# Scheduling changes in three stages: decay-row loads in the SSD groups, order of the averaging matmuls in combine, and PSUM banks of the early up-projection products

A Trainium2 kernel in Tile, reviewed for correctness before it was run.

## The reference

~~~python
import math
import jax, jax.numpy as jnp
from jax import lax
import numpy as np
D_MODEL = 1024
BATCH = 1
SEQ = 1024
DEPTH = 1
CONV_DIM = D_MODEL
CONV_KERNEL = 31
SSM_EXPAND = 2
SSM_DIM = SSM_EXPAND * D_MODEL
SSM_HEAD_DIM = 64
SSM_HEADS = SSM_DIM // SSM_HEAD_DIM
SSM_GROUPS = 4
SSM_STATE = 128
SSM_CONV = 4
SSM_CHUNK = 128
SSM_BC = 2 * SSM_GROUPS * SSM_STATE
FFN_DIM = 2816
FFN_CONV = 3
DN_ALPHA = (2 * DEPTH) ** 0.25
DN_BETA = (8 * DEPTH) ** -0.25
LN_EPS = 1e-5
RMS_EPS = 1e-5
IN_SIZES = (2 * CONV_DIM, SSM_DIM, SSM_DIM + SSM_BC, SSM_HEADS, D_MODEL, D_MODEL)
IN_DIM = sum(IN_SIZES)
kernel_name = "hybrid_conformer_ssd_deepnorm"
def layer_norm(x, g, b):
    xf = x.astype(jnp.float32)
    mu = jnp.mean(xf, axis=-1, keepdims=True)
    var = jnp.mean(jnp.square(xf - mu), axis=-1, keepdims=True)
    return ((xf - mu) * lax.rsqrt(var + LN_EPS) * g.astype(jnp.float32)
            + b.astype(jnp.float32)).astype(x.dtype)
def causal_dwconv(x, w, b):
    k = w.shape[0]
    y = lax.conv_general_dilated(
        x, w[:, None, :].astype(x.dtype), window_strides=(1,),
        padding=[(k - 1, 0)], dimension_numbers=("NWC", "WIO", "NWC"),
        feature_group_count=x.shape[-1])
    return y + b.astype(x.dtype)
def split_in(u):
    idx = [int(v) for v in np.cumsum(IN_SIZES)[:-1]]
    return jnp.split(u, idx, axis=-1)
def conformer_branch(u_glu, dw_w, dw_b, ln_g, ln_b, w_out):
    a, g = jnp.split(u_glu, 2, axis=-1)
    v = a * jax.nn.sigmoid(g)
    v = causal_dwconv(v, dw_w, dw_b)
    v = jax.nn.silu(layer_norm(v, ln_g, ln_b))
    return v @ w_out
def ssd_chunked(x, dt, a_head, bm, cm):
    b, t, h, p = x.shape
    g, n = bm.shape[2], bm.shape[3]
    r = h // g
    L = SSM_CHUNK
    c = t // L
    xs = (x * dt[..., None]).reshape(b, c, L, g, r, p)
    a = (dt * a_head).reshape(b, c, L, g, r).transpose(0, 1, 3, 4, 2)
    bc = bm.reshape(b, c, L, g, n)
    cc = cm.reshape(b, c, L, g, n)
    a_cs = jnp.cumsum(a, axis=-1)
    seg = a_cs[..., :, None] - a_cs[..., None, :]
    causal = jnp.tril(jnp.ones((L, L), dtype=bool))
    decay = jnp.where(causal, jnp.exp(jnp.where(causal, seg, 0.0)), 0.0)
    cb = jnp.einsum("bclgn,bcsgn->bcgls", cc, bc)
    y_diag = jnp.einsum("bcgrls,bcsgrp->bclgrp", cb[:, :, :, None] * decay, xs)
    decay_states = jnp.exp(a_cs[..., -1:] - a_cs)
    states = jnp.einsum("bclgn,bcgrl,bclgrp->bcgrpn", bc, decay_states, xs)
    chunk_decay = jnp.exp(a_cs[..., -1])
    def step(carry, inp):
        s_c, d_c = inp
        return d_c[..., None, None] * carry + s_c, carry
    init = jnp.zeros((b, g, r, p, n), states.dtype)
    _, prev = lax.scan(step, init, (jnp.moveaxis(states, 1, 0),
                                    jnp.moveaxis(chunk_decay, 1, 0)))
    prev = jnp.moveaxis(prev, 0, 1)
    y_off = jnp.einsum("bclgn,bcgrpn,bcgrl->bclgrp", cc, prev, jnp.exp(a_cs))
    return (y_diag + y_off).reshape(b, t, h, p)
def ssd_branch(z, xbc, dt_raw, conv_w, conv_b, dt_bias, a_log, d_skip, norm_w, w_out):
    bsz, t, _ = z.shape
    xbc = jax.nn.silu(causal_dwconv(xbc, conv_w, conv_b))
    gn = SSM_GROUPS * SSM_STATE
    xs = xbc[..., :SSM_DIM]
    bm = xbc[..., SSM_DIM:SSM_DIM + gn].reshape(bsz, t, SSM_GROUPS, SSM_STATE)
    cm = xbc[..., SSM_DIM + gn:].reshape(bsz, t, SSM_GROUPS, SSM_STATE)
    dt = jax.nn.softplus(dt_raw.astype(jnp.float32) + dt_bias.astype(jnp.float32))
    a_head = -jnp.exp(a_log.astype(jnp.float32))
    xh = xs.reshape(bsz, t, SSM_HEADS, SSM_HEAD_DIM).astype(jnp.float32)
    y = ssd_chunked(xh, dt, a_head, bm.astype(jnp.float32), cm.astype(jnp.float32))
    y = y + xh * d_skip.astype(jnp.float32)[:, None]
    yg = (y.reshape(bsz, t, SSM_DIM) * jax.nn.silu(z.astype(jnp.float32)))
    yg = yg.reshape(bsz, t, SSM_GROUPS, SSM_DIM // SSM_GROUPS)
    yg = yg * lax.rsqrt(jnp.mean(jnp.square(yg), axis=-1, keepdims=True) + RMS_EPS)
    yn = (yg.reshape(bsz, t, SSM_DIM) * norm_w.astype(jnp.float32)).astype(z.dtype)
    return yn @ w_out
def conv_ffn(h, w_up, dw_w, dw_b, w_down):
    u = causal_dwconv(h @ w_up, dw_w, dw_b)
    gate, val = jnp.split(u, 2, axis=-1)
    return (jax.nn.silu(gate) * val) @ w_down
def setup_inputs(seed: int = 0) -> dict:
    key = jax.random.key(seed)
    ks = jax.random.split(key, 32)
    f32 = jnp.float32
    nrm = lambda k, shape, s: (jax.random.normal(k, shape, f32) * s).astype(f32)
    gain = lambda k, shape: 1.0 + 0.05 * jax.random.normal(k, shape, f32)
    small = lambda k, shape: 0.02 * jax.random.normal(k, shape, f32)
    dt0 = jnp.exp(jax.random.uniform(ks[12], (DEPTH, SSM_HEADS), f32)
                  * (math.log(0.1) - math.log(0.001)) + math.log(0.001))
    return {
        "x": jax.random.normal(ks[0], (BATCH, SEQ, D_MODEL), f32),
        "ln_in_g": gain(ks[1], (D_MODEL,)),
        "ln_in_b": small(ks[2], (D_MODEL,)),
        "w_in": nrm(ks[3], (DEPTH, D_MODEL, IN_DIM), D_MODEL ** -0.5),
        "conv_dw_w": nrm(ks[4], (DEPTH, CONV_KERNEL, CONV_DIM), CONV_KERNEL ** -0.5),
        "conv_dw_b": small(ks[5], (DEPTH, CONV_DIM)),
        "conv_ln_g": gain(ks[6], (DEPTH, CONV_DIM)),
        "conv_ln_b": small(ks[7], (DEPTH, CONV_DIM)),
        "w_conv_out": nrm(ks[8], (DEPTH, CONV_DIM, D_MODEL), DN_BETA * CONV_DIM ** -0.5),
        "ssm_conv_w": nrm(ks[9], (DEPTH, SSM_CONV, SSM_DIM + SSM_BC), SSM_CONV ** -0.5),
        "ssm_conv_b": small(ks[10], (DEPTH, SSM_DIM + SSM_BC)),
        "ssm_dt_bias": dt0 + jnp.log(-jnp.expm1(-dt0)),
        "ssm_a_log": jnp.log(jax.random.uniform(ks[13], (DEPTH, SSM_HEADS), f32, 1.0, 16.0)),
        "ssm_d": gain(ks[14], (DEPTH, SSM_HEADS)),
        "ssm_norm_w": gain(ks[15], (DEPTH, SSM_DIM)),
        "w_ssm_out": nrm(ks[16], (DEPTH, SSM_DIM, D_MODEL), DN_BETA * SSM_DIM ** -0.5),
        "w_o": nrm(ks[17], (DEPTH, D_MODEL, D_MODEL), DN_BETA * D_MODEL ** -0.5),
        "ln1_g": gain(ks[18], (DEPTH, D_MODEL)),
        "ln1_b": small(ks[19], (DEPTH, D_MODEL)),
        "w_ffn_up": nrm(ks[20], (DEPTH, D_MODEL, 2 * FFN_DIM), DN_BETA * D_MODEL ** -0.5),
        "ffn_dw_w": nrm(ks[21], (DEPTH, FFN_CONV, 2 * FFN_DIM), FFN_CONV ** -0.5),
        "ffn_dw_b": small(ks[22], (DEPTH, 2 * FFN_DIM)),
        "w_ffn_down": nrm(ks[23], (DEPTH, FFN_DIM, D_MODEL), DN_BETA * FFN_DIM ** -0.5),
        "ln2_g": gain(ks[24], (DEPTH, D_MODEL)),
        "ln2_b": small(ks[25], (DEPTH, D_MODEL)),
    }
def reference(x, ln_in_g, ln_in_b, w_in, conv_dw_w, conv_dw_b, conv_ln_g, conv_ln_b,
              w_conv_out, ssm_conv_w, ssm_conv_b, ssm_dt_bias, ssm_a_log, ssm_d,
              ssm_norm_w, w_ssm_out, w_o, ln1_g, ln1_b, w_ffn_up, ffn_dw_w, ffn_dw_b,
              w_ffn_down, ln2_g, ln2_b):
    h = layer_norm(x, ln_in_g, ln_in_b)
    for l in range(DEPTH):
        u = h @ w_in[l]
        u_glu, z, xbc, dt_raw, gate_a, gate_b = split_in(u)
        y_a = conformer_branch(u_glu, conv_dw_w[l], conv_dw_b[l], conv_ln_g[l],
                               conv_ln_b[l], w_conv_out[l])
        y_b = ssd_branch(z, xbc, dt_raw, ssm_conv_w[l], ssm_conv_b[l], ssm_dt_bias[l],
                         ssm_a_log[l], ssm_d[l], ssm_norm_w[l], w_ssm_out[l])
        mix = (jax.nn.sigmoid(gate_a) * y_a + jax.nn.sigmoid(gate_b) * y_b) @ w_o[l]
        h = layer_norm(DN_ALPHA * h + mix, ln1_g[l], ln1_b[l])
        ffn = conv_ffn(h, w_ffn_up[l], ffn_dw_w[l], ffn_dw_b[l], w_ffn_down[l])
        h = layer_norm(DN_ALPHA * h + ffn, ln2_g[l], ln2_b[l])
    return h
_drawn_inputs = setup_inputs
def setup_inputs(seed=0):
    import zlib
    import numpy as np
    out = dict(_drawn_inputs(seed))
    spreads = {}
    factors = {'ln_in_b': 2.68,
     'conv_dw_b': 8.0,
     'conv_ln_g': 8.0,
     'conv_ln_b': 43.425,
     'ssm_conv_b': 8.0,
     'ssm_d': 8.0,
     'ssm_norm_w': 6.706,
     'ln1_b': 2.833,
     'ffn_dw_b': 8.0,
     'ln2_b': 2.812}
    for name, (base, spread) in spreads.items():
        noise = np.random.default_rng([zlib.crc32(name.encode()), seed]).standard_normal(out[name].shape)
        drawn = base * np.exp(spread * noise) if base else spread * noise
        out[name] = __import__('jax').numpy.asarray(drawn.astype(out[name].dtype))
    for name, factor in factors.items():
        out[name] = (out[name] * factor).astype(out[name].dtype)
    return out
~~~

## The kernel before

This version passed the check below.

Parts that the change does not touch are left out, as marked.

~~~python
from contextlib import ExitStack
import concourse.bass as bass
import concourse.tile as tile
from concourse import mybir
from concourse.masks import make_identity, make_lower_triangular, make_upper_triangular
from concourse._compat import with_exitstack
F32 = mybir.dt.float32
F32R = mybir.dt.float32r
AF = mybir.ActivationFunctionType
ALU = mybir.AluOpType
AX = mybir.AxisListType
PSUM = bass.MemoryType.PSUM
DRAM = bass.MemoryType.DRAM
P = 128
D = 1024
T = 1024
HALF = 512
KD = D // P
FF = 2816
NF = FF // P
KC = 31
LEAD = 8
HEADS = 32
GROUPS = 4
HP = 64
ALPHA = 2.0 ** 0.25
EPS = 1e-5
PC_DTB = 0
PC_CW = 1
PC_CB = PC_CW + 8 * KC
PC_LG = PC_CB + 8
PC_LB = PC_LG + 8
PC_SW = PC_LB + 8
PC_SB = PC_SW + 24 * 4
PC_FW = PC_SB + 24
PC_FB = PC_FW + 44 * 3
PC_N = PC_FB + 44
RW_ING, RW_INB, RW_1G, RW_1B, RW_2G, RW_2B = (i * D for i in range(6))
RW_AL = 6 * D
RW_N = RW_AL + HEADS
CT_A, CT_G, CT_X, CT_B, CT_C, CT_DT, CT_GA, CT_GB = 0, 8, 16, 32, 36, 40, 41, 49
CT_N = 57
# ... lines 43 to 57 left out
):
    nc = tc.nc
    V, A, G, TE, SY = nc.vector, nc.scalar, nc.gpsimd, nc.tensor, nc.sync
    def pool(name, bufs=1, **kw):
        return tc.tile_pool(name=name, bufs=bufs, reuse_waits="tile", **kw)
    const = ctx.enter_context(tc.tile_pool(name="const", bufs=1))
    big = ctx.enter_context(tc.tile_pool(name="big", bufs=2))
    wst = ctx.enter_context(tc.tile_pool(name="wst", bufs=3))
    wsp = ctx.enter_context(tc.tile_pool(name="wsp", bufs=3))
    dram = ctx.enter_context(tc.tile_pool(name="scr", bufs=1, space=DRAM))
    pacc = ctx.enter_context(tc.tile_pool(name="pacc", bufs=4, space=PSUM))
    psm = ctx.enter_context(tc.tile_pool(name="psm", bufs=4, space=PSUM))
    n_ps = [0]
    def bank(which):
        n_ps[0] += 1
        pl, tag = (pacc, "acc") if which else (psm, "sm")
        return pl.tile([P, 512], F32, tag=tag, name=f"{tag}{n_ps[0]}")
    ident = const.tile([P, P], F32, name="ident")
    make_identity(nc, ident)
    edge = ctx.enter_context(pool("edge", side="right"))
    edge.tile([P, 56], F32, name="edge")
    mean_stack = ExitStack()
    mean_w = mean_stack.enter_context(pool("mean", side="right")).tile([P, P], F32R, name="mean_w")
    state_stack = ExitStack()
    statep = state_stack.enter_context(pool("states", side="right"))
    upper = statep.tile([P, P], F32, name="upper")
    make_upper_triangular(nc, upper, 1.0, diag=True)
    later = statep.tile([P, P], F32, name="later")
    make_lower_triangular(nc, later, 1.0, diag=False)
    ones = statep.tile([P, P], F32, name="ones")
    V.memset(ones, 1.0)
    V.tensor_scalar_mul(mean_w, ones, 1.0 / D)
    eps = const.tile([P, 1], F32, name="eps")
    V.memset(eps, EPS)
    pc = const.tile([P, PC_N + 88], F32, name="pc")
    statep.tile([P, 48], F32, name="state_pad")
    a_log = statep.tile([P, HEADS], F32, name="a_log")
    nskip = statep.tile([P, 2, 16], F32, name="nskip")
    u_halo = statep.tile([P, 24, 3], F32, name="u_halo")
    G.memset(u_halo, 0.0)
    v_halo = statep.tile([P, 8, KC - 1], F32, name="v_halo")
    G.memset(v_halo, 0.0)
    states = [statep.tile([P, HALF], F32, name=f"state{g}") for g in range(GROUPS)]
    dts = [statep.tile([P, 4, HEADS], F32, name=n) for n in ("dtv", "wds")]
    edc = statep.tile([P, 2, 4, HEADS], F32, name="edc")
    cums = statep.tile([P, 4, HEADS], F32, name="cums")
    h_scr = [dram.tile([HALF, D], F32, name=f"h_scr{i}") for i in range(2)]
    h1_scr = dram.tile([T, D], F32, name="h1_scr")
    first_scr = [dram.tile([2, P, HALF], F32, name=f"first_scr{j}") for j in range(LEAD)]
    NK = NF // 2
    b11_scr = [dram.tile([P, HALF], F32, name=f"b11_scr{k}") for k in range(NK)]
    b2_scr, t32_scr, t41_scr = (
        [dram.tile([P, T], F32, name=f"{n}_scr{k}") for k in range(NK)] for n in ("b2", "t32", "t41")
    )
    c_scr = [dram.tile([8, P, HALF], F32, name=f"c_scr{i}") for i in range(2)]
    g_scr = [dram.tile([8, P, HALF], F32, name=f"g_scr{i}") for i in range(2)]
    e_scr = [dram.tile([HEADS, HALF], F32, name=f"e_scr{i}") for i in range(2)]
    cum_scr = [dram.tile([4, HEADS, P], F32, name=f"cum_scr{i}") for i in range(2)]
    r_scr = [dram.tile([GROUPS, HALF], F32, name=f"r_scr{i}") for i in range(2)]
    y_scr = [dram.tile([8, P, HALF], F32, name=f"y_scr{i}") for i in range(2)]
    def weights(src, name, pl=None, eng=None, bufs=None):
        with tc.high_priority(offset=4000):
            st = wst.tile([P, D], F32, tag="st", name=f"st_{name}")
            SY.dma_start(st, src)
            w = (pl or wsp).tile([P, 2, D], F32R, tag="w", bufs=bufs, name=f"w_{name}")
            A.copy(w[:, 0, :], st)
# ... lines 124 to 127 left out
    def raw_weights(ct, name):
        st = wst.tile([P, D], F32, tag="st", name=f"st_{name}")
        SY.dma_start(st, wcol[ct])
        return st
    def split_weights(st, name):
        w = wsp.tile([P, 2, D], F32R, tag="w", name=f"w_{name}")
# ... lines 134 to 138 left out
    def weights_side_by_side(st, name):
        w = wsp.tile([P, 2, D], F32R, tag="w", name=f"w_{name}")
# ... lines 141 to 145 left out
        return wv
    def big_tile(name):
        return big.tile([P, 2, KD, HALF], F32R, tag="big", name=name)
    def mm3(ps, wa, xa, start, stop, more=False):
        TE.matmul(ps, wa(0), xa(0), start=start, stop=False, skip_group_check=more)
        TE.matmul(ps, wa(0), xa(1), start=False, stop=False, skip_group_check=more)
        TE.matmul(ps, wa(1), xa(0), start=False, stop=stop, skip_group_check=more)
    def project(ps, w, xs):
        for k in range(KD):
            mm3(
                ps,
                lambda i: w[:, i, k * P : (k + 1) * P],
                lambda i: xs[:, i, k, :],
                k == 0,
                k == KD - 1,
            )
    def split_to(dst, j, src):
        A.copy(dst[:, 0, j, :], src)
        V.tensor_tensor(
            out=dst[:, 1, j, :], in0=src, in1=dst[:, 0, j, :].bitcast(F32), op=ALU.subtract
        )
    def transposed(src, q):
        pt = bank(0)
        for i in range(4):
            TE.transpose(
                pt[:, i * P : (i + 1) * P], src[:, (q + i) * P : (q + i + 1) * P], ident
            )
        return pt.rearrange("p (k t) -> p k t", k=4)
    def transpose_to(dst, src, t, k0, n):
        for q in range(0, n, 4):
            pv = transposed(src, q)
            hi = dst[:, 0, k0 + q : k0 + q + 4, t * P : (t + 1) * P]
            lo = dst[:, 1, k0 + q : k0 + q + 4, t * P : (t + 1) * P]
            A.copy(hi, pv)
            V.tensor_tensor(out=lo, in0=pv, in1=hi.bitcast(F32), op=ALU.subtract)
    def row(pl, start, n, name, tag=None):
        r = pl.tile([P, n], F32, tag=tag or name, name=name)
        SY.dma_start(r, prow[start : start + n].partition_broadcast(P))
        return r
    def ln_part(pl, t, st, q):
        V.bn_stats(out=st[:, q, :], in_=t[:, q * 512 : (q + 1) * 512])
    def ln_stats(pl, tiles, name, sts=None):
        n = len(tiles)
        mv = pl.tile([P, n, 2], F32, tag="ln_mv", bufs=2, name=f"mv_{name}")
        rs = pl.tile([P, n], F32, tag="ln_rs", bufs=2, name=f"rs_{name}")
        for i, t in enumerate(tiles):
            if sts:
                st = sts[i]
            else:
                st = pl.tile([P, 2, 6], F32, tag="ln_st", bufs=2, name=f"st_{name}{i}")
# ... lines 196 to 208 left out
    def ln_first():
        hT = big_tile("hT0")
        et = mybir.EngineType
        with pool("lnin0", side="right") as pl:
            xts, raw = [], []
            with tc.high_priority(offset=8000), tc.manual_schedule(
                engines={et.Activation, et.DVE, et.PE}
            ):
                A.activation(out=pl.tile([P, 1], F32, name="warm"), in_=eps, func=AF.Sqrt)
                for t in range(4):
                    xt = pl.tile([P, D], F32, tag="x", bufs=4, name=f"x0_{t}")
                    SY.dma_start(xt, x[t * P : (t + 1) * P, :])
                    xts.append(xt)
                    if t == 1:
                        gb = [row(pl, RW_ING, D, "in_g"), row(pl, RW_INB, D, "in_b")]
                    for ct in ((), (), (CT_DT, CT_B), (CT_C,))[t]:
                        raw.append(raw_weights(ct, f"first{ct}"))
                SY.dma_start(pc[:, :PC_N], pcol[:, :PC_N])
                SY.dma_start(a_log, prow[RW_AL : RW_AL + HEADS].partition_broadcast(P))
                SY.dma_start(nskip.rearrange("p i k -> p (i k)"), pcol[:, PC_N:])
                mvs = [pl.tile([P, 1, 2], F32, name=f"mv_in{t}") for t in range(4)]
                rss = [pl.tile([P, 1], F32, name=f"rs_in{t}") for t in range(4)]
                work = pl.tile([P, D], F32, name="ln_work")
                pts = {}
                def stats(t):
                    st = pl.tile([P, 2, 6], F32, name=f"st_in{t}")
# ... lines 235 to 238 left out
                def sums(t):
                    mean, var = mvs[t][:, 0, 0:1], mvs[t][:, 0, 1:2]
                    A.activation(out=work, in_=xts[t], func=AF.Identity, accum_out=var)
                    A.mul(mean, var, -1.0 / D)
                    A.activation(out=work, in_=xts[t], func=AF.Square, bias=mean, accum_out=var)
                    A.activation(out=rss[t], in_=var, func=AF.Sqrt, bias=eps, scale=1.0 / D)
                def norm(*ts):
                    for t in ts:
                        V.reciprocal(out=rss[t], in_=rss[t])
                        V.scalar_tensor_tensor(
                            out=xts[t], in0=xts[t], scalar=mvs[t][:, 0, 0:1], in1=gb[0],
                            op0=ALU.subtract if t < 2 else ALU.add, op1=ALU.mult,
                        )
                    for t in ts:
                        V.scalar_tensor_tensor(
                            out=xts[t], in0=xts[t], scalar=rss[t], in1=gb[1],
                            op0=ALU.mult, op1=ALU.add,
                        )
# ... lines 257 to 271 left out
                ws = []
                def columns(i, q, parts):
                    ts = slice(q * 256, (q + 1) * 256)
                    n = len(parts)
# ... lines 276 to 312 left out
    def ln_in():
        hT = big_tile("hT1")
        with pool("lnin1", side="right") as pl:
            xts = []
            with tc.high_priority(offset=6000):
                for t in range(4):
                    xt = pl.tile([P, D], F32, tag="x", bufs=4, name=f"x1_{t}")
# ... lines 320 to 328 left out
    def time_steps(pl, hh, ps):
        n2 = 2 * HEADS
        dtc = pl.tile([n2, HALF], F32, tag="yo", bufs=2, name=f"dtc{hh}")
# ... lines 332 to 339 left out
        work = pl.tile([P, 8 * P], F32, tag="m", bufs=2, name=f"sp{hh}")
# ... lines 341 to 376 left out
        eh = pl.tile([P, HALF], F32, tag="yo", bufs=2, name=f"sp_eh{hh}")[:, :P]
        cum = pl.tile([P, HALF], F32, tag="xsd", name=f"sp_cum{hh}")[:, :P]
# ... lines 379 to 387 left out
        for i, m in enumerate((later, ones)):
            TE.matmul(pe[:, i * n : (i + 1) * n], m, a, start=True, stop=True)
        ev = edc.rearrange("p i c h -> p (i c h)")
        A.activation(out=ev, in_=pe[:, : 2 * n], func=AF.Exp)
        V.tensor_mul(wds, dtv, edc[:, 0].rearrange("p c h -> p (c h)"))
    def column(hh, hT, ct):
        ps = bank(1)
        project(ps, weights(wcol[ct], f"c{hh}_{ct}"), hT)
        return ps
    def first_columns(hT):
        with tc.high_priority(offset=4000):
            wd = weights_side_by_side(raw_weights(CT_DT, "first_dt"), "first_dt")
        ws = [weights(wcol[ct], f"c1_{ct}") for ct in (CT_B, CT_C)]
        pss = [bank(1) for _ in range(3)]
        for j in range(2):
            for k in range(KD):
                TE.matmul(
                    pss[0][: 2 * HEADS],
                    wd[:, k, :],
# ... lines 407 to 410 left out
        for w, ps in zip(ws, pss[1:]):
            project(ps, w, hT)
        return pss
    def conv4(pl, hh, ps, j):
        u = pl.tile([P, HALF + 3], F32, tag="u", bufs=3, name=f"u{hh}_{j}")
        o = pl.tile([P, HALF], F32, tag="xbc", bufs=12, name=f"xbc{hh}_{j}")
# ... lines 417 to 433 left out
    def glu(pl, hh, hT, i):
        pa, pg = bank(1), bank(1)
        wa = weights(wcol[CT_A + i], f"ga{hh}_{i}")
        project(pa, wa, hT)
        wg = weights(wcol[CT_G + i], f"gg{hh}_{i}")
        project(pg, wg, hT)
        v = pl.tile([P, HALF + KC - 1], F32, tag="v", bufs=4, name=f"v{hh}_{i}")
        s = pl.tile([P, HALF], F32, tag="sig", name=f"sig{hh}_{i}")
        A.activation(out=s, in_=pg, func=AF.Sigmoid)
        A.copy(v[:, : KC - 1], v_halo[:, i, :])
        V.tensor_mul(v[:, KC - 1 :], pa, s)
# ... lines 445 to 447 left out
    def conv31(pl, hh, vs):
        accs = {}
        for i, v in vs:
            wc = PC_CW + i * KC
            c = pl.tile([P, HALF], F32, tag="c", bufs=2, name=f"c{hh}_{i}")
# ... lines 453 to 473 left out
    def z_gate(pl, hh, hT, g):
        zs = []
        for i in range(0, 4, 2):
            pss = [bank(1) for _ in range(2)]
            for k, ps in enumerate(pss):
                project(ps, weights(wz[4 * g + i + k], f"z{hh}_{g}_{i + k}"), hT)
            for k, ps in enumerate(pss):
                z = pl.tile([P, HALF], F32, tag="zs", bufs=5, name=f"zs{hh}_{g}_{i + k}")
                A.activation(out=z, in_=ps, func=AF.Silu)
                zs.append(z)
        return zs
    def ssd_group(pl, hh, g, xT, BT, CT, gate):
        S = states[g]
        h8 = slice(8 * g, 8 * g + 8)
        acc = pl.tile([P, 4, HALF], F32, tag="ys", name=f"ys{hh}_{g}")
        ev = e_scr[hh].rearrange("(g i j) t -> g j i t", j=2, i=4)
        for j in range(2):
            G.dma_start(acc[j * HP : (j + 1) * HP], ev[g, j].partition_broadcast(HP))
        def heads(t):
            return t.rearrange("p (h q) -> p h q", h=8)
        def per_head(t):
            return t.unsqueeze(2).to_broadcast([P, 8, HP])
        def by_tile(t):
            return t.rearrange("p (i t) -> p i t", i=4)
        for c in range(4):
            nm = f"{hh}_{g}_{c}"
            cs = slice(c * P, (c + 1) * P)
            first = hh == 0 and c == 0
            last = hh == 1 and c == 3
            px = bank(0)
            for i in range(4):
                TE.transpose(px[:, i * P : (i + 1) * P], xT[i][:, cs], ident)
            pb = bank(0)
            if not last:
                TE.transpose(pb[:, :P], BT[:, cs], ident)
            TE.matmul(pb[:, P : 2 * P], BT[:, cs], CT[:, cs], start=True, stop=True)
            if not last:
                bt = pl.tile([P, P], F32, tag="bt", name=f"bt{nm}")
                A.copy(bt, pb[:, :P])
            m = pl.tile([P, 8, P], F32, tag="m", bufs=2, name=f"m{nm}")
            mf = m.rearrange("p h l -> p (h l)")
            G.dma_start(
                mf, cum_scr[hh][c, h8].rearrange("h l -> (h l)").partition_broadcast(P)
            )
            for h in range(8):
                k = 8 * g + h
                A.activation(
                    out=m[:, h, :], in_=m[:, h, :], func=AF.Relu, scale=-1.0,
                    bias=cums[:, c, k : k + 1],
                )
            A.activation(out=mf, in_=mf, func=AF.Exp, scale=-1.0)
            cbm = pl.tile([P, P], F32, tag="cbm", name=f"cbm{nm}")
            V.tensor_mul(cbm, pb[:, P : 2 * P], upper)
            xs = pl.tile([P, HALF], F32, tag="xs", name=f"xs{nm}")
            V.tensor_tensor(
                out=heads(xs), in0=heads(px), in1=per_head(dts[0][:, c, h8]), op=ALU.mult
            )
            if not last:
                xsd = pl.tile([P, HALF], F32, tag="xsd", name=f"xsd{nm}")
# ... lines 533 to 536 left out
            if not first:
                po = bank(0)
                for i in range(4):
                    ts = slice(i * P, (i + 1) * P)
                    TE.matmul(po[:, ts], S[:, ts], CT[:, cs], start=True, stop=True)
                V.tensor_tensor(out=acc[:, :, cs], in0=by_tile(po), in1=acc[:, :, cs], op=ALU.mult)
            py = bank(0)
            for h in range(8):
                masked = TE.matmul(
                    py[h % 2 * HP : (h % 2 + 1) * HP, h // 2 * P : (h // 2 + 1) * P],
                    xs[:, h * HP : (h + 1) * HP],
# ... lines 548 to 551 left out
            if not last:
                pn = bank(0)
                with tc.issue_after(masked.ins):
                    TE.matmul(pn, bt, xsd, start=True, stop=True)
                if first:
                    V.tensor_copy(S, pn)
                else:
                    V.tensor_tensor(
                        out=heads(S), in0=heads(S), in1=per_head(edc[:, 1, c, h8]), op=ALU.mult
                    )
                    V.tensor_add(S, S, pn)
            if first:
                A.copy(acc[:, :, cs], by_tile(py))
            else:
                V.tensor_tensor(out=acc[:, :, cs], in0=acc[:, :, cs], in1=by_tile(py), op=ALU.add)
        zs = gate()
        ss = pl.tile([P, HALF], F32, tag="ss", name=f"ss{hh}_{g}")
        for i, y in enumerate(xT):
# ... lines 570 to 577 left out
            else:
                sq = pl.tile([P, HALF], F32, tag="yo", bufs=2, name=f"sq{hh}_{g}_{i}")
                A.activation(out=sq, in_=y, func=AF.Square)
                V.tensor_add(ss, ss, sq)
        def normed(yT):
            pm = bank(0)
            for c in range(4):
                TE.matmul(
                    pm[c * HEADS : (c + 1) * HEADS, :P],
                    ones[:, :HEADS],
                    ss[:, c * P : (c + 1) * P],
# ... lines 589 to 591 left out
            r = pl.tile([P, P], F32, tag="rr", name=f"rr{hh}_{g}")
            A.activation(out=r, in_=pm[:, :P], func=AF.Sqrt, bias=eps, scale=1.0 / HALF)
            V.reciprocal(out=r, in_=r)
            rd = r_scr[hh][g]
            G.dma_start(rd.rearrange("(c t) -> c t", c=4), r[::HEADS, :])
            G.dma_start(ss, rd.partition_broadcast(P))
            for i, y in enumerate(xT):
                k = 4 * g + i
# ... lines 600 to 602 left out
                )
                split_to(yT, (g % 2) * 4 + i, y)
        return normed
    def ssm_out_first(pl, hh, yT):
        for j in range(8):
            w = weights(wssm[j, 0], f"so{hh}_{j}")
            ps = bank(1)
            project(ps, w, yT)
            y = pl.tile([P, HALF], F32, tag="ya", bufs=2, name=f"ya{hh}_{j}")
            A.copy(y, ps)
            SY.dma_start(y_scr[hh][j], y)
    def mixers(hh, hT, pre):
        pre = pre or first_columns(hT)
        with pool(f"mixers{hh}") as pl:
            time_steps(pl, hh, pre[0])
            for g in range(GROUPS):
                BT = conv4(pl, hh, column(hh, hT, CT_B + g) if g else pre[1], 16 + g)
                CT = conv4(pl, hh, column(hh, hT, CT_C + g) if g else pre[2], 20 + g)
# ... lines 621 to 623 left out
                if g == 3:
                    ssm_out_first(pl, hh, yT)
                if g % 2:
                    yT = big_tile(f"yT{hh}_{g - 1}")
                if g:
                    done(yT)
                vs = [(i, glu(pl, hh, hT, i)) for i in (2 * g, 2 * g + 1)]
                done = ssd_group(pl, hh, g, xT, BT, CT, lambda: z_gate(pl, hh, hT, g))
                with tc.high_priority(offset=-1500):
                    conv31(pl, hh, vs)
            for j in range(8):
                pg = bank(1)
                project(pg, weights(wcol[CT_GA + j], f"gt{hh}_{j}"), hT)
                ga = pl.tile([P, HALF], F32, tag="ya", bufs=2, name=f"gt{hh}_{j}")
                A.activation(out=ga, in_=pg, func=AF.Sigmoid)
                SY.dma_start(g_scr[hh][j], ga)
                if j == 1:
                    done(yT)
        return yT
    def combine(hh, hT, yT):
        with pool(f"comb{hh}") as pl:
            mb, gates = [], {}
            def gate(j):
                pg = bank(1)
                project(pg, weights(wcol[CT_GB + j], f"gb{hh}_{j}"), hT)
                gb = pl.tile([P, HALF], F32, tag="gate", bufs=3, name=f"gb{hh}_{j}")
                A.activation(out=gb, in_=pg, func=AF.Sigmoid)
                gates[j] = gb
            gate(0)
            gate(1)
            for j in range(8):
                if 0 < j < 7:
                    gate(j + 1)
                gb = gates[j]
                ya = pl.tile([P, HALF], F32, tag="yb", bufs=2, name=f"yb{hh}_{j}")
                SY.dma_start(ya, y_scr[hh][j])
                ps = bank(1)
                project(ps, weights(wssm[j, 1], f"sp{hh}_{j}"), yT)
                m = pl.tile([P, HALF], F32, tag=f"mb{j}", name=f"mb{hh}_{j}")
                V.tensor_add(m, ya, ps)
                V.tensor_mul(m, m, gb)
                mb.append(m)
            with tc.high_priority(offset=300):
                cs = []
                for i in range(8):
                    c = pl.tile([P, HALF], F32, tag=f"c{i}", name=f"cc{hh}_{i}")
                    SY.dma_start(c, c_scr[hh][i])
                    cs.append(c)
                def temp(name, bufs=1):
                    return pl.tile([P, HALF], F32, tag=name, bufs=bufs, name=f"{name}_{hh}")
                def averaged(src, name):
                    parts = pl.tile([P, 2, HALF], F32R, tag="avg", name=f"avg{name}_{hh}")
                    A.copy(parts[:, 0], src)
                    V.tensor_tensor(
                        out=parts[:, 1], in0=src, in1=parts[:, 0].bitcast(F32), op=ALU.subtract
                    )
                    ps = bank(0)
                    for i in range(2):
                        TE.matmul(ps, mean_w, parts[:, i], start=i == 0, stop=i == 1)
                    return ps
                mean = temp("mean")
                G.tensor_add(mean, cs[0], cs[1])
                for c in cs[2:]:
                    G.tensor_add(mean, mean, c)
                pm = averaged(mean, "m")
                var = temp("var")
                for i, c in enumerate(cs):
                    V.tensor_tensor(out=c, in0=c, in1=pm, op=ALU.subtract)
                    if i == 0:
                        A.activation(out=var, in_=c, func=AF.Square)
                    else:
                        sq = pl.tile([P, HALF], F32, tag="sq", bufs=2, name=f"csq{hh}_{i}")
                        A.activation(out=sq, in_=c, func=AF.Square)
                        G.tensor_add(var, var, sq)
                pv = averaged(var, "v")
                A.activation(out=var, in_=pv, func=AF.Sqrt, bias=eps)
                V.reciprocal(out=var, in_=var)
                sT = pl.tile([P, 2, KD, HALF], F32R, tag="sT", name=f"sT{hh}")
                for i, c in enumerate(cs):
                    V.tensor_mul(c, c, var)
                    A.activation(
                        out=c,
# ... lines 706 to 712 left out
            for j in range(8):
                ga = pl.tile([P, HALF], F32, tag="gate", bufs=3, name=f"gl{hh}_{j}")
                SY.dma_start(ga, g_scr[hh][j])
                ps = bank(1)
                project(ps, weights(wconv[j], f"co{hh}_{j}"), sT)
                V.tensor_mul(ga, ga, ps)
                V.tensor_add(mb[j], mb[j], ga)
                split_to(mixT, j, mb[j])
        return mixT
    def out_proj(pl, rs, hh, mixT):
# ... lines 723 to 726 left out
        sts = [pl.tile([P, 2, 6], F32, name=f"st_o{hh}_{t}") for t in range(4)]
        for q in range(2):
            pss = [bank(1) for _ in range(4)]
            for kp in range(4):
                w = weights(wo[q, kp], f"wo{hh}_{q}_{kp}")
                for t in range(4):
                    for k in range(2):
                        mm3(
                            pss[t],
                            lambda i: mixT[:, i, 2 * kp + k, t * P : (t + 1) * P],
# ... lines 737 to 749 left out
    def out_proj_pairs(pl, rs, mixT, g, b, done):
        for t in range(4):
            SY.dma_start(rs[t], h_scr[1][t * P : (t + 1) * P, :])
        for pair in range(2):
            ts = (2 * pair, 2 * pair + 1)
            pss = {(t, q): bank(1) for t in ts for q in range(2)}
            for kp in range(4):
                for q in range(2):
                    w = weights(wo[q, kp], f"wo1_{pair}_{q}_{kp}")
                    for t in ts:
                        for k in range(2):
                            mm3(
                                pss[t, q],
                                lambda i: mixT[:, i, 2 * kp + k, t * P : (t + 1) * P],
# ... lines 764 to 777 left out
    def product(ps, w, xs, first):
        for k in range(4):
            mm3(
                ps,
                lambda i: w(i)[:, k * P : (k + 1) * P],
# ... lines 783 to 787 left out
    def split_pair(pl, src, name, n=D, bufs=None, tag="w"):
        w = pl.tile([P, 2, n], F32R, tag=tag, bufs=bufs, name=f"w_{name}")
        A.copy(w[:, 0, :], src)
        V.tensor_tensor(out=w[:, 1, :], in0=src, in1=w[:, 0, :].bitcast(F32), op=ALU.subtract)
        return w
    def ffn_blocks(tp, qp, mixT):
        g, b = row(tp, RW_1G, D, "ln1_g"), row(tp, RW_1B, D, "ln1_b")
        rows = [tp.tile([P, D], F32, tag="row", bufs=3, name=f"r{t}") for t in range(4)]
        for t in range(4):
            SY.dma_start(rows[t], h1_scr[t * P : (t + 1) * P, :])
        def by_channels(r):
            pv = []
            for q in range(2):
                pt = bank(0)
                for i in range(4):
                    c = (4 * q + i) * P
                    TE.transpose(pt[:, i * P : (i + 1) * P], r[:, c : c + P], ident)
                pv.append(pt.rearrange("p (k t) -> p k t", k=4))
            return pv
        def parts(dst, src):
            A.copy(dst(0), src)
            V.tensor_tensor(out=dst(1), in0=src, in1=dst(0).bitcast(F32), op=ALU.subtract)
        b1 = big_tile("h1b1")
        raw = tp.tile([P, KD, HALF], F32, name="h1raw")
        for t in range(4):
            ts = slice(t * P, (t + 1) * P)
            for q, pv in enumerate(by_channels(rows[t])):
                ks = slice(4 * q, 4 * q + 4)
                parts(lambda i: b1[:, i, ks, ts], pv)
                A.copy(raw[:, ks, ts], pv)
        sums = [qp.tile([P, 2, 4, HALF], F32R, name=f"h1s{i}") for i in (1, 2, 3)]
        rest = [tp.tile([P, D], F32, tag="row", bufs=3, name=f"r{4 + t}") for t in range(4)]
        b2, kept = [], []
        def block_sums(t):
            SY.dma_start(h1_scr[HALF + t * P : HALF + (t + 1) * P, :], rest[t])
            e = V if t == 3 else G
            ts = slice(t * P, (t + 1) * P)
            b12, b22 = by_channels(rest[t])
            t0, t1, t2 = (
                tp.tile([P, 4, P], F32, tag=f"ts{i}", bufs=n, name=f"ts{i}_{t}")
# ... lines 828 to 831 left out
            V.tensor_tensor(out=t0, in0=t0, in1=b22, op=ALU.subtract)
            parts(lambda i: sums[0][:, i, :, ts], b22)
            V.tensor_tensor(out=t2, in0=t0, in1=raw[:, 0:4, ts], op=ALU.subtract)
            parts(lambda i: sums[2][:, i, :, ts], t2)
            parts(lambda i: sums[1][:, i, :, ts], t1)
            e.tensor_tensor(out=t2, in0=raw[:, 4:8, ts], in1=t2, op=ALU.add)
            kept.append((ts, t0, t2))
            if t >= 2:
                if not b2:
                    b2.append(big_tile("h1b2"))
                for ks, t3, t4 in kept:
                    parts(lambda i: b2[0][:, i, 0:4, ks], t3)
                    parts(lambda i: b2[0][:, i, 4:8, ks], t4)
                kept.clear()
        out_proj_pairs(tp, rest, mixT, g, b, block_sums)
# ... lines 847 to 855 left out
    def up_first(upp, fp, bl, j):
        if j < LEAD - 1:
            t = weights(wup[2 * j], f"ue{j}")
            w = [t[:, i, :] for i in range(2)]
        else:
            with tc.high_priority(offset=4000):
                st = wst.tile([P, D], F32, tag="st", name=f"st_ue{j}")
                SY.dma_start(st, wup[2 * j])
                w = [upp.tile([P, D], F32R, tag="o", bufs=3, name=f"ue{i}_{j}") for i in range(2)]
                A.copy(w[0], st)
                V.tensor_tensor(out=w[1], in0=st, in1=w[0].bitcast(F32), op=ALU.subtract)
        ps = bank(1)
        for q, block in enumerate(("b11", "b21")):
            product(ps, lambda i: w[i][:, q * HALF : (q + 1) * HALF], bl[block], q == 0)
            f = fp.tile([P, HALF], F32, tag="first", bufs=2, name=f"first{q}_{j}")
            A.copy(f, ps)
            A.dma_start(first_scr[j][q], f)
    def up_weights(upp, j):
        with tc.high_priority(offset=2000):
            r1 = wst.tile([P, D], F32, tag="st", name=f"ra{j}")
            SY.dma_start(r1, wup[2 * j])
            if j:
                r2 = upp.tile([P, D], F32, tag="raw", bufs=3, name=f"rb{j}")
            else:
                r2 = wst.tile([P, D], F32, tag="st", name=f"rb{j}")
            SY.dma_start(r2, wup[2 * j + 1])
            a11, a12, a21, a22 = r1[:, :HALF], r1[:, HALF:], r2[:, :HALF], r2[:, HALF:]
            ue = None if j < LEAD else split_pair(wsp, r1, f"ue{j}")
            s3 = upp.tile([P, HALF], F32, tag="s3", name=f"s3_{j}")
            V.tensor_tensor(out=s3, in0=a11, in1=a21, op=ALU.add)
# ... lines 886 to 892 left out
    def up_pair(upp, us, bl, j, kept, ws):
        ue, w24, w10, w3 = ws or up_weights(upp, j)
        ug, uv = us[2 * j % 4], us[(2 * j + 1) % 4]
        s = upp.tile([P, HALF], F32, tag="s", bufs=3, name=f"s{j}")
        early, late = slice(2, 2 + HALF), slice(2 + HALF, 2 + T)
        ps, pz = bank(1), bank(0)
        def t2():
            product(ps, lambda i: w24[:, i, :HALF], bl["t2"], False)
            with tc.high_priority(offset=300):
                A.copy(s, ps)
        if ue:
            product(ps, lambda i: ue[:, i, :HALF], bl["b11"], True)
            with tc.high_priority(offset=300):
                A.copy(s, ps)
        else:
            with tc.high_priority(offset=2500):
                SY.dma_start(s, first_scr[j][0])
            with tc.high_priority(offset=300):
                A.copy(ps, s)
            SY.dma_start(ug[:, early], first_scr[j][1])
            t2()
        yield
        if ue:
            py = bank(1)
            product(py, lambda i: ue[:, i, HALF:], bl["b21"], True)
            with tc.high_priority(offset=300):
                V.tensor_tensor(out=ug[:, early], in0=s, in1=py, op=ALU.add)
            t2()
        product(pz, lambda i: w3[:, i], bl["t3"], True)
        product(ps, lambda i: w10[:, i, :HALF], bl["t1"], False)
        with tc.high_priority(offset=300):
            A.copy(uv[:, late], ps)
            V.tensor_tensor(out=uv[:, late], in0=pz, in1=uv[:, late], op=ALU.subtract)
        yield
        product(ps, lambda i: w24[:, i, HALF:], bl["b22"], False)
        A.copy(ug[:, late], ps)
        product(pz, lambda i: w10[:, i, HALF:], bl["t4"], False)
        V.tensor_tensor(out=uv[:, early], in0=pz, in1=s, op=ALU.subtract)
        os = []
        j = j // 2 + j % 2 * NK
        for jj, u in ((j, ug), (NF + j, uv)):
            o = upp.tile([P, T], F32, tag="o", bufs=3, name=f"fo{jj}")
# ... lines 935 to 971 left out
    def down(upp, dp):
        LAST, EARLY = 8, 5
        X, Y = [bank(1) for _ in range(4)], [bank(0) for _ in range(4)]
# ... lines 975 to 978 left out
        c4 = [dp.tile([P, HALF], F32, name=f"c4_{k}") for k in range(NK - 1)]
        c4.append(upp.tile([P, HALF], F32, tag="s3", name="c4_last"))
        rs = [rows[:, t * D : (t + 1) * D] for t in range(8)]
        sts = [dp.tile([P, 2, 6], F32, name=f"st_f{t}") for t in range(8)]
        E, L = slice(0, HALF), slice(HALF, D)
        gb = []
        def load_rows(p, w):
# ... lines 986 to 992 left out
            if p == 2:
                dp.tile([P, 32], F32, name="down_pad")
                for n, start in (("g", RW_2G), ("b", RW_2B)):
                    r = upp.tile([P, D], F32, tag="o", bufs=3, name=f"ln2_{n}")
# ... lines 997 to 1001 left out
        def raw(name):
# ... lines 1003 to 1005 left out
            return pl.tile([P, D], F32, tag=tag, bufs=3, name=f"{name}_{n_raw}")
        last = []
        def load(p, k):
# ... lines 1009 to 1019 left out
            with tc.high_priority(offset=4000):
# ... lines 1021 to 1055 left out
                else:
                    own = n_steps % 2 and n_steps > 2
                    w = (dp if own else wsp).tile(
# ... lines 1059 to 1079 left out
        def own(ps, r, cs, op):
            V.scalar_tensor_tensor(out=r[:, cs], in0=r[:, cs], scalar=ALPHA, in1=ps, op0=ALU.mult, op1=op)
        def more(ps, r, cs, op):
            V.tensor_tensor(out=r[:, cs], in0=r[:, cs], in1=ps, op=op)
        def one(t):
# ... lines 1085 to 1136 left out
    with pool("rows0") as pl:
        rs = [pl.tile([P, D], F32, name=f"r0_{t}") for t in range(4)]
# ... lines 1139 to 1150 left out
    us = [upp.tile([P, T + n], F32, name=f"u{i}") for i, n in enumerate((8, 8, 48))]
# ... lines 1152 to 1159 left out
    us.append(up.tile([P, T + 2], F32, name="u3"))
# ... lines 1161 to 1176 left out
_OUT = "out_0_dram"
# ... lines 1178 to 1243 left out
def kernel(**inputs):
# ... lines 1245 to 1248 left out
    args = [
        nc.dram_tensor(k, v.shape, mybir.dt.from_np(v.dtype), kind="ExternalInput").ap()
        for k, v in arrays.items()
    ]
    args.append(nc.dram_tensor(_OUT, (T, D), F32, kind="ExternalOutput").ap())
# ... lines 1254 to 1258 left out
~~~

## The change

The change removes stalls without altering the arithmetic. The decay-row load of a group's first chunk is issued before the two large loads into `acc`, so ScalarE can start on the mask sooner. In `combine`, the layer-norm averaging matmuls are queued behind chosen projection matmuls through `tc.issue_after`, so TensorE does not stand waiting for the statistics; `mm3` and `project` return their last matmul for this. In `up_first`, each of the two products takes its own accumulator bank, so the second need not wait for the first to be copied out.

~~~diff
--- before.py
+++ after.py
@@ -148,18 +148,19 @@
         return big.tile([P, 2, KD, HALF], F32R, tag="big", name=name)
     def mm3(ps, wa, xa, start, stop, more=False):
         TE.matmul(ps, wa(0), xa(0), start=start, stop=False, skip_group_check=more)
         TE.matmul(ps, wa(0), xa(1), start=False, stop=False, skip_group_check=more)
-        TE.matmul(ps, wa(1), xa(0), start=False, stop=stop, skip_group_check=more)
+        return TE.matmul(ps, wa(1), xa(0), start=False, stop=stop, skip_group_check=more)
     def project(ps, w, xs):
         for k in range(KD):
-            mm3(
+            end = mm3(
                 ps,
                 lambda i: w[:, i, k * P : (k + 1) * P],
                 lambda i: xs[:, i, k, :],
                 k == 0,
                 k == KD - 1,
             )
+        return end.ins
     def split_to(dst, j, src):
         A.copy(dst[:, 0, j, :], src)
         V.tensor_tensor(
             out=dst[:, 1, j, :], in0=src, in1=dst[:, 0, j, :].bitcast(F32), op=ALU.subtract
@@ -485,8 +486,16 @@
     def ssd_group(pl, hh, g, xT, BT, CT, gate):
         S = states[g]
         h8 = slice(8 * g, 8 * g + 8)
         acc = pl.tile([P, 4, HALF], F32, tag="ys", name=f"ys{hh}_{g}")
+        def mask_rows(c):
+            m = pl.tile([P, 8, P], F32, tag="m", bufs=2, name=f"m{hh}_{g}_{c}")
+            G.dma_start(
+                m.rearrange("p h l -> p (h l)"),
+                cum_scr[hh][c, h8].rearrange("h l -> (h l)").partition_broadcast(P),
+            )
+            return m
+        m0 = mask_rows(0)
         ev = e_scr[hh].rearrange("(g i j) t -> g j i t", j=2, i=4)
         for j in range(2):
             G.dma_start(acc[j * HP : (j + 1) * HP], ev[g, j].partition_broadcast(HP))
         def heads(t):
@@ -509,13 +518,10 @@
             TE.matmul(pb[:, P : 2 * P], BT[:, cs], CT[:, cs], start=True, stop=True)
             if not last:
                 bt = pl.tile([P, P], F32, tag="bt", name=f"bt{nm}")
                 A.copy(bt, pb[:, :P])
-            m = pl.tile([P, 8, P], F32, tag="m", bufs=2, name=f"m{nm}")
+            m = mask_rows(c) if c else m0
             mf = m.rearrange("p h l -> p (h l)")
-            G.dma_start(
-                mf, cum_scr[hh][c, h8].rearrange("h l -> (h l)").partition_broadcast(P)
-            )
             for h in range(8):
                 k = 8 * g + h
                 A.activation(
                     out=m[:, h, :], in_=m[:, h, :], func=AF.Relu, scale=-1.0,
@@ -641,12 +647,12 @@
                     done(yT)
         return yT
     def combine(hh, hT, yT):
         with pool(f"comb{hh}") as pl:
-            mb, gates = [], {}
+            mb, gates, ends = [], {}, {}
             def gate(j):
                 pg = bank(1)
-                project(pg, weights(wcol[CT_GB + j], f"gb{hh}_{j}"), hT)
+                ends["gb", j] = project(pg, weights(wcol[CT_GB + j], f"gb{hh}_{j}"), hT)
                 gb = pl.tile([P, HALF], F32, tag="gate", bufs=3, name=f"gb{hh}_{j}")
                 A.activation(out=gb, in_=pg, func=AF.Sigmoid)
                 gates[j] = gb
             gate(0)
@@ -657,9 +663,9 @@
                 gb = gates[j]
                 ya = pl.tile([P, HALF], F32, tag="yb", bufs=2, name=f"yb{hh}_{j}")
                 SY.dma_start(ya, y_scr[hh][j])
                 ps = bank(1)
-                project(ps, weights(wssm[j, 1], f"sp{hh}_{j}"), yT)
+                ends["sp", j] = project(ps, weights(wssm[j, 1], f"sp{hh}_{j}"), yT)
                 m = pl.tile([P, HALF], F32, tag=f"mb{j}", name=f"mb{hh}_{j}")
                 V.tensor_add(m, ya, ps)
                 V.tensor_mul(m, m, gb)
                 mb.append(m)
@@ -670,23 +676,24 @@
                     SY.dma_start(c, c_scr[hh][i])
                     cs.append(c)
                 def temp(name, bufs=1):
                     return pl.tile([P, HALF], F32, tag=name, bufs=bufs, name=f"{name}_{hh}")
-                def averaged(src, name):
+                def averaged(src, name, end):
                     parts = pl.tile([P, 2, HALF], F32R, tag="avg", name=f"avg{name}_{hh}")
                     A.copy(parts[:, 0], src)
                     V.tensor_tensor(
                         out=parts[:, 1], in0=src, in1=parts[:, 0].bitcast(F32), op=ALU.subtract
                     )
                     ps = bank(0)
-                    for i in range(2):
-                        TE.matmul(ps, mean_w, parts[:, i], start=i == 0, stop=i == 1)
+                    with tc.issue_after(end):
+                        for i in range(2):
+                            TE.matmul(ps, mean_w, parts[:, i], start=i == 0, stop=i == 1)
                     return ps
                 mean = temp("mean")
                 G.tensor_add(mean, cs[0], cs[1])
                 for c in cs[2:]:
                     G.tensor_add(mean, mean, c)
-                pm = averaged(mean, "m")
+                pm = averaged(mean, "m", ends[("sp", 2) if hh else ("gb", 3)])
                 var = temp("var")
                 for i, c in enumerate(cs):
                     V.tensor_tensor(out=c, in0=c, in1=pm, op=ALU.subtract)
                     if i == 0:
@@ -694,9 +701,9 @@
                     else:
                         sq = pl.tile([P, HALF], F32, tag="sq", bufs=2, name=f"csq{hh}_{i}")
                         A.activation(out=sq, in_=c, func=AF.Square)
                         G.tensor_add(var, var, sq)
-                pv = averaged(var, "v")
+                pv = averaged(var, "v", ends["gb", 5])
                 A.activation(out=var, in_=pv, func=AF.Sqrt, bias=eps)
                 V.reciprocal(out=var, in_=var)
                 sT = pl.tile([P, 2, KD, HALF], F32R, tag="sT", name=f"sT{hh}")
                 for i, c in enumerate(cs):
@@ -863,10 +870,10 @@
                 SY.dma_start(st, wup[2 * j])
                 w = [upp.tile([P, D], F32R, tag="o", bufs=3, name=f"ue{i}_{j}") for i in range(2)]
                 A.copy(w[0], st)
                 V.tensor_tensor(out=w[1], in0=st, in1=w[0].bitcast(F32), op=ALU.subtract)
-        ps = bank(1)
         for q, block in enumerate(("b11", "b21")):
+            ps = bank(1)
             product(ps, lambda i: w[i][:, q * HALF : (q + 1) * HALF], bl[block], q == 0)
             f = fp.tile([P, HALF], F32, tag="first", bufs=2, name=f"first{q}_{j}")
             A.copy(f, ps)
             A.dma_start(first_scr[j][q], f)
~~~

## The check

The check is the build for the chip, then a run in the instruction-level simulator with its race detector on. The run must end, and the outputs must be finite and agree with the reference within bounds. The ways it can end:

A. it passes
B. a data race: two accesses to the same memory (SBUF, PSUM or DRAM) that nothing orders, a PSUM bank conflict among them
C. a semaphore race: a wait that different increments can meet, or an increment or clear that is not ordered with a wait and can change what the wait sees
D. deadlock or hang: instructions wait on each other for ever, whether the build finds the cycle, the simulator stops, or the run times out
E. NaN or inf turns up in an output or on the way
F. wrong values: finite, but they differ from the reference by more than the check allows
G. a read of memory that was never written or still holds another tile's data, or an access out of bounds
H. the build refuses the kernel: no space, an operand or instruction that the hardware rules do not allow, or a check of the builder such as low-precision accumulation
I. the chip stops the program with an error

## The review, before the run

**Least trusted: `up_first`.** The old code took one bank per `j` and ran two products into it. `product(..., q == 0)` starts the accumulation only for `q == 0`. The `q == 1` product therefore added to the first, and the second copy stored A11·B11 + A12·B21.

The consumer confirms this. With `ue` set, `up_pair` opens `py` with `True` and writes `ug[:, early] = s + py`. Without `ue`, it loads `first_scr[j][1]` straight into `ug[:, early]`. So `first_scr[j][1]` must hold the full sum.

After the change, `ps = bank(1)` runs inside the loop while the flag is still `q == 0`. The `q == 1` product goes to a new `acc` tile, and none of its 12 matmuls (4 k-steps of 3) carries `start`. Nothing else writes that tile first. The A11·B11 term stays in the other bank and never arrives.

What the new bank adds depends on its written-bits. The PSUM page of the Trainium skill says that a matmul without the start flag adds where the bit is set, and that other engines' writes do not change the bits. The four `pacc` banks have already carried full 512-column projections, so their bits are set. The existing seed `A.copy(ps, s)` followed by a product with `False` relies on the same state. The result is A12·B21 plus an earlier tile's finite contents.

With four slots in rotation, `q == 0` and `q == 1` land in different banks. A chance reuse of one slot could not hold for all eight `j`.

Size of the error: `LEAD` = 8 of `NF` = 22 gate blocks, 512 time steps each. The full pre-activation has a standard deviation near 0.6 and the lost half near 0.42, with stale values added. The gate convolution, `silu` and down projection carry this into the first 512 rows of the output, far beyond rounding.

Other checks on this path:
- Race: the new tile's first matmul waits for the release of the slot's previous tile, so every access is ordered.
- Group check: the existing seeded accumulation with `False` suggests that `product` passes `more=True`, which skips it. Those lines are not shown. If so, the group check has no reason to object.
- Stale read: the simulator might count the accumulation as a read of another tile's bytes and refuse it. The later `A.copy(f, ps)` reads bytes this tile has written. This is the main alternative.
- NaN: the banks have all been written long before, so none is expected.

**Decay rows in `ssd_group`.** Tag `m` has 2 slots, and the order of first writes among its tiles is unchanged. `m0` needs `cum_scr`, written by `time_steps` and tracked as a DRAM tile, and a slot freed by chunk 2 of the previous group. The `acc` loads wait for the work on `acc` that follows chunk 3 of that group, which is later, so moving `m0` ahead of them on the GpSimd queue makes no cycle. Chunks 1 to 3 call `mask_rows(c)` where the load stood before. Shape, rearrange and broadcast are the same. Safe.

**`issue_after` in `combine`.** `masked.ins` is already passed to it, so `end.ins` has the right type. Keys `("gb", 3)`, `("sp", 2)` and `("gb", 5)` all exist, since the loop to `j == 7` finishes before `averaged` is called. The edges point from earlier PE work to later PE work.

Those projections need `acc` banks, weight slots, `gate` slots (3) and `yb` slots (2). All of these are freed by the per-`j` work, and none waits on the averages. The averages use `sm` banks, whose later tiles come after them in code. No cycle.

**Return values.** `mm3` returns its third matmul, and `project` returns the `.ins` of the last one. Callers that ignore the result are unaffected.

**Slots in `up_first`.** Two `acc` tiles per `j` out of four, each freed by its own copy. No deadlock seen.

Chances: A 3%, B 2%, C 1%, D 2%, E 2%, F 51%, G 35%, H 3%, I 1%.

Forecast: F.

## The result

The version read memory that it had not written, or went out of bounds.

~~~text
RuntimeError: Attempt to read data for psum tensor acc416_10980 (id: 416) accessed memory that's potentially conflicting with
  - acc408_10716 (line 74, id: 408)
~~~

## The repair

A later version passed the same check. Against the failing version:

~~~diff
--- before.py
+++ after.py
@@ -865,24 +865,31 @@
             t = weights(wup[2 * j], f"ue{j}")
             w = [t[:, i, :] for i in range(2)]
         else:
             with tc.high_priority(offset=4000):
                 st = wst.tile([P, D], F32, tag="st", name=f"st_ue{j}")
                 SY.dma_start(st, wup[2 * j])
                 w = [upp.tile([P, D], F32R, tag="o", bufs=3, name=f"ue{i}_{j}") for i in range(2)]
                 A.copy(w[0], st)
                 V.tensor_tensor(out=w[1], in0=st, in1=w[0].bitcast(F32), op=ALU.subtract)
+        alone = j == LEAD - 2
+        ps, fs = bank(1), []
         for q, block in enumerate(("b11", "b21")):
-            ps = bank(1)
-            product(ps, lambda i: w[i][:, q * HALF : (q + 1) * HALF], bl[block], q == 0)
+            if q and alone:
+                ps = bank(1)
+            product(ps, lambda i: w[i][:, q * HALF : (q + 1) * HALF], bl[block], alone or q == 0)
             f = fp.tile([P, HALF], F32, tag="first", bufs=2, name=f"first{q}_{j}")
-            A.copy(f, ps)
+            if q and alone:
+                V.tensor_tensor(out=f, in0=fs[0], in1=ps, op=ALU.add)
+            else:
+                A.copy(f, ps)
             A.dma_start(first_scr[j][q], f)
+            fs.append(f)
     def up_weights(upp, j):
         with tc.high_priority(offset=2000):
             r1 = wst.tile([P, D], F32, tag="st", name=f"ra{j}")
             SY.dma_start(r1, wup[2 * j])
             if j:
                 r2 = upp.tile([P, D], F32, tag="raw", bufs=3, name=f"rb{j}")
             else:
                 r2 = wst.tile([P, D], F32, tag="st", name=f"rb{j}")
             SY.dma_start(r2, wup[2 * j + 1])
~~~

## Why

**The fault.** It lies in `up_first`. The change moved `ps = bank(1)` inside `for q, block in enumerate(("b11", "b21")):` and left the start flag of `product` as `q == 0`. Before the change, both products went into one tile. The first opened the accumulation, and the second added to bytes that the same tile had just written.

After the change, the `q == 1` product gets a fresh `acc` tile and is called with `False`. Nothing writes that tile first, and its opening matmul carries no start flag.

**How the message comes about.**
1. `bank(1)` draws from `pacc`, which has `bufs=4` and the single tag `acc`. The new tile takes over a slot that an earlier `acc` tile held.
2. Matmuls of that earlier tile left the written-bits of the bank set. A matmul without the start flag adds where the bit is set, so it must read what is there.
3. Those bytes still belong to the earlier tile. The simulator refuses the read: the memory to be read for `acc416_10980` conflicts with the earlier tile `acc408_10716`. The `line 74` in the message is the `return pl.tile(...)` line of `bank`, reached by counting down the listing.

The run stops there, before any output is compared. A second error lies behind the first. `first_scr[j][1]` must hold the full sum A11·B11 + A12·B21, because `up_pair` loads it straight into `ug[:, early]`. With two separate banks the A11·B11 term never reaches the second one.

**The repair.** For every `j` except `LEAD - 2`, the one bank taken before the loop serves both products again. The flag `alone or q == 0` is then `q == 0`, so the second product accumulates in the tile the first one wrote. This restores the old behaviour.

For `j == LEAD - 2`, which is 6, the second bank stays. Two lines make it correct:
- The flag `alone or q == 0` is true for both products. The new bank is opened by a start and nothing old is read.
- `V.tensor_tensor(out=f, in0=fs[0], in1=ps, op=ALU.add)` puts the missing term back.

The list `fs` only keeps the first copy within reach. Tag `first` has two slots, so `fs[0]` and the new `f` exist together.

This is a cure, not a silencing. Setting the flag to true for both products without the add would remove the stale read and still store only A12·B21, a wrong value (not run).

**What has nothing to do with it.** The repair leaves `mask_rows`, the `tc.issue_after(end)` block and the new return values of `mm3` and `project` as they were. The version that passed contains them.

**What is not settled.** The message names tiles, not the instruction or the trip of `j`. `n_ps` counts both PSUM pools, and some calls of `bank` lie in lines left out, so the two tile numbers do not give the trip here. That the reader is the accumulating matmul follows from the code and from where the repair acts. Whether the values would have failed the comparison was not run.

## On a chip

Yes, it would do harm on a chip. By the PSUM page of the Trainium skill, a matmul without the start flag adds to whatever the bank holds where the written-bit is set, and no error is raised. By the code, `first_scr[j][1]` would then hold an earlier tile's contents plus A12·B21, without A11·B11; this was not run on a chip.

## The review in hindsight

The review named the cause: a fresh `acc` tile per product, a start flag still `q == 0`, set written-bits, and a lost term. It then chose F at 51% over G at 35%.

The step that went wrong is the doubt in "the simulator might count the accumulation as a read of another tile's bytes and refuse it". The review had already written that the result is "A12·B21 plus an earlier tile's finite contents". To add those contents is to read them. The simulator refuses such a read by an accumulating matmul of bytes that belong to an earlier tile, and that refusal comes before any comparison of outputs. The two statements together decide the letter.

One comparison was right about the written-bits but left out a difference that matters for the letter: "The existing seed `A.copy(ps, s)` followed by a product with `False` relies on the same state." Both rely on set bits, but the seed writes the new tile first, so its product adds to that tile's own bytes. In `up_first` no such write stands before the second product. That difference was visible in the code before any run.

Other verdicts held up: the decay rows, the `issue_after` edges and the key lookups were called safe, and they remain in the version that passed.

## What to carry to other kernels

When a change gives an accumulation a new PSUM tile, check whether the first matmul into that tile carries the start flag. A matmul without the flag adds to the bank where the written-bits are set, so on a reused slot that nothing has written since, it reads another tile's data. If the tile is seeded by VectorE or ScalarE instead, check the state of the written-bits too: those writes do not change the bits, and a nonzero seed is overwritten where the bit is clear. Then check whether the old shared bank also carried a sum that later code needs. If it did, setting the start flag alone is not enough: the missing term must be added back, or the shared bank kept for both products.
